# A change to a kernel

A Trainium2 kernel in Tile for eight cores. Each change is traced through the code before it is run; then its result is given, and at the end why.

## The inputs

From the reference program:

~~~python
D_MODEL = 1024
BATCH = 1
SEQ = 512
DEPTH = 1
N_META = 16
D_CONV_GRP = D_MODEL
CONV_WIDTH = 3
CONV_HEADS = 8
SSD_HEADS = 16
SSD_HEAD_DIM = 64
D_SSD = SSD_HEADS * SSD_HEAD_DIM
SSD_GROUPS = 4
D_STATE = 128
SSD_CONV = 4
CHUNK = 128
D_MIX = D_CONV_GRP + D_SSD
SSD_XBC = D_SSD + 2 * SSD_GROUPS * D_STATE
D_IN_PROJ = 3 * D_CONV_GRP + D_SSD + SSD_XBC + SSD_HEADS
N_EXPERTS = 32
TOP_K = 4
D_FF = D_MODEL
SWIGLU_ALPHA = 1.702
SWIGLU_LIMIT = 7.0
MOE_BLOCK = 128
EPS = 1e-5
kernel_name = "hymba_conv_ssd_moe_layer"
_drawn_inputs = setup_float32
def setup_float32(seed: int = 0) -> dict:
    key = jax.random.key(0)
    ks = jax.random.split(key, 24)
    f32 = jnp.float32
    nrm = lambda k, shp, s: jax.random.normal(k, shp, f32) * s
    dt = jnp.exp(jax.random.uniform(ks[9], (DEPTH, SSD_HEADS), f32)
                 * (jnp.log(0.1) - jnp.log(0.001)) + jnp.log(0.001))
    return {
        "x": nrm(ks[0], (BATCH, SEQ, D_MODEL), 1.0),
        "meta_tokens": nrm(ks[1], (N_META, D_MODEL), 1.0),
        "norm_mix_w": 1.0 + nrm(ks[2], (DEPTH, D_MODEL), 0.02),
        "w_in": nrm(ks[3], (DEPTH, D_MODEL, D_IN_PROJ), D_MODEL ** -0.5),
        "conv_short_w": nrm(ks[4], (DEPTH, CONV_WIDTH, D_CONV_GRP), CONV_WIDTH ** -0.5),
        "conv_norm_w": 1.0 + nrm(ks[5], (DEPTH, D_CONV_GRP), 0.02),
        "ssd_conv_w": nrm(ks[6], (DEPTH, SSD_CONV, SSD_XBC), SSD_CONV ** -0.5),
        "ssd_conv_b": nrm(ks[7], (DEPTH, SSD_XBC), 0.01),
        "ssd_dt_bias": dt + jnp.log(-jnp.expm1(-dt)),
        "ssd_a_log": jnp.log(jax.random.uniform(ks[8], (DEPTH, SSD_HEADS), f32, 1.0, 16.0)),
        "ssd_d": 1.0 + nrm(ks[10], (DEPTH, SSD_HEADS), 0.1),
        "ssd_norm_w": 1.0 + nrm(ks[11], (DEPTH, D_SSD), 0.02),
        "w_out": nrm(ks[12], (DEPTH, D_MIX, D_MODEL), D_MIX ** -0.5),
        "norm_ffn_w": 1.0 + nrm(ks[13], (DEPTH, D_MODEL), 0.02),
        "router_w": nrm(ks[14], (DEPTH, D_MODEL, N_EXPERTS), D_MODEL ** -0.5),
        "router_b": nrm(ks[15], (DEPTH, N_EXPERTS), 0.01),
        "w_gate_up": nrm(ks[16], (DEPTH, N_EXPERTS, D_MODEL, 2 * D_FF), D_MODEL ** -0.5),
        "b_gate_up": nrm(ks[17], (DEPTH, N_EXPERTS, 2 * D_FF), 0.01),
        "w_down": nrm(ks[18], (DEPTH, N_EXPERTS, D_FF, D_MODEL), D_FF ** -0.5),
        "b_down": nrm(ks[19], (DEPTH, N_EXPERTS, D_MODEL), 0.01),
        "norm_final_w": 1.0 + nrm(ks[20], (D_MODEL,), 0.02),
    }
def setup_float32(seed=0):
    import zlib
    import numpy as np
    out = dict(_drawn_inputs(seed))
    spreads = {}
    factors = {'b_gate_up': 8.0, 'b_down': 8.0, 'norm_final_w': 2.946}
    for name, (base, spread) in spreads.items():
        noise = np.random.default_rng([zlib.crc32(name.encode()), seed]).standard_normal(out[name].shape)
        drawn = base * np.exp(spread * noise) if base else spread * noise
        out[name] = __import__('jax').numpy.asarray(drawn.astype(out[name].dtype))
    for name, factor in factors.items():
        out[name] = (out[name] * factor).astype(out[name].dtype)
    return out
def setup_inputs():
    return {k: jnp.asarray(v).astype(jnp.bfloat16) for k, v in setup_float32(0).items()}
~~~

## The kernel

This version passes the check below. Parts that the changes do not touch are left out, as marked.

~~~python
from concourse import mybir
import concourse.bass as bass
ALL = ("core_a", "core_b", "hbm")
AF = mybir.ActivationFunctionType
OP = mybir.AluOpType
BF = mybir.dt.bfloat16
F32 = mybir.dt.float32
AX = mybir.AxisListType
ET = mybir.EngineType
EPS = 1e-5
C = 96
NSLOT = 8
LNEXP = "natural_log_exp_and_others"
SILU = "silu_and_others"
DBG = {}
def input_shard_spec():
    return {
        "w_gate_up": (None, ALL, None, None),
        "w_down": (None, ALL, None, None),
        "b_gate_up": (None, ALL, None),
        "b_down": (None, ALL, None),
        "conv_short_w": (None, None, ALL),
        "conv_norm_w": (None, ALL),
        "ssd_norm_w": (None, ALL),
        "ssd_dt_bias": (None, ALL),
        "ssd_a_log": (None, ALL),
        "ssd_d": (None, ALL),
    }
def kernel(tc, ins, outs):
    nc = tc.nc
    out = outs[0]
    V, A, T, G, SP = nc.vector, nc.scalar, nc.tensor, nc.gpsimd, nc.sync
    GROUPS = [list(range(8))]
    pid = nc.partition_id()
    grp = pid // 2
    def dbg(name, ap):
        if name in DBG:
            d = nc.dram_tensor("dbg_" + name, list(ap.shape), ap.dtype)
            SP.dma_start(out=d[tuple(slice(None) for _ in ap.shape)], in_=ap)
    def dep(a, b, why):
        tc.add_manual_dep(a.ins, b.ins.name,
                          mybir.DependencyInfo(mybir.DependencyClass.Sync, mybir.DependencyReason.DATA), reason=why)
    def gather_all(dst, src, stream):
        with tc.collective(replica_groups=GROUPS, shared_outs=[dst], sems=1, stream=stream) as cc:
            inc = cc.remote_dma_broadcast_einops(dst, src, remote_sem=cc.sems[0], repeat="R p f -> S p R f")
            cc.wait_inc(cc.sems[0], inc, acquire=[dst])
    with (
        tc.sbuf_pool(name="keep", bufs=1) as kp,
        tc.sbuf_pool(name="wts", bufs=NSLOT) as wp,
    ):
        hpay = [kp.tile([128, 2, 194], BF, name=f"hpay{i}") for i in range(2)]
        hall = [kp.tile([128, 8, 388], BF, name=f"hall{i}") for i in range(2)]
        vb = kp.tile([128, 72], F32, name="vb")
        rbt = kp.tile([128, 32], BF, name="rbt")
        bdn = kp.tile([4, 1024], BF, name="bdn")
        epsc = kp.tile([128, 1], F32, name="epsc")
        onec = kp.tile([128, 1], F32, name="onec")
        ones = kp.tile([128, 128], BF, name="ones")
        ident = kp.tile([128, 128], BF, name="ident")
        Us = kp.tile([128, 128], BF, name="Us")
        iota1 = kp.tile([128, C], BF, name="iota1")
        esel = kp.tile([4, 4, C], BF, name="esel")
        with (
            tc.sbuf_pool(name="mx", bufs=1) as mp,
            tc.sbuf_pool(name="sp", bufs=2) as sp_,
            tc.psum_pool(name="pm", bufs=2) as pm,
            tc.manual_schedule(engines={ET.Activation}),
        ):
            A.preload_act_table_set(LNEXP)
            X = wp.tile([128, 8192], BF, name="xslot", tag="w")
            W = wp.tile([128, 8192], BF, name="winslot", tag="w")
            xt = X[:, 0:4096].rearrange("p (t d) -> p t d", t=4)
            xn = X[:, 4096:8192].rearrange("p (t d) -> p t d", t=4)
            xm = mp.tile([16, 2, 1024], BF, name="xm", tag="acc")
            rowsA = mp.tile([32, 128], BF, name="rowsA")
            rowsB = mp.tile([72, 128], BF, name="rowsB")
            x2 = ins["x"][0].rearrange("(t p) d -> t p d", p=128)
            for t in range(4):
                SP.dma_start(out=xt[:, t], in_=x2[t])
            SP.dma_start(out=xm[:, 0], in_=ins["meta_tokens"][:, :])
            V.memset(rowsA[:], 0.0)
            A.dma_start(out=rowsA[0:8, :], in_=ins["norm_mix_w"][0].rearrange("(k p) -> k p", p=128))
            w3 = ins["w_in"][0].rearrange("(k p) e -> p k e", p=128)
            offs = {"B": 5120 + grp * 128, "C": 5632 + grp * 128, "xs": 4096 + pid * 128, "z": 3072 + pid * 128,
                    "cx": 2048 + pid * 128, "cc": 1024 + pid * 128, "cb": pid * 128}
            win = {}
# ... lines 87 to 92 left out
            G.memset(ones[:], 1.0)
            G.affine_select(out=ident[:], in_=ones[:], compare_op=OP.is_equal, fill=0.0, base=0,
                            pattern=[[-1, 128]], channel_multiplier=1)
            V.memset(epsc[:], EPS)
            V.memset(onec[:], 1.0)
            for q, off in enumerate([pid * 128, 1024 + grp * 128, 1536 + grp * 128]):
                G.dma_start(out=rowsA[8 + 4 * q:12 + 4 * q, :], in_=ins["ssd_conv_w"][0, :, bass.ds(off, 128)])
                G.dma_start(out=rowsA[20 + q:21 + q, :], in_=ins["ssd_conv_b"][:, bass.ds(off, 128)])
            dtb = mp.tile([128, 2], BF, name="dtb")
            G.dma_start(out=dtb[:], in_=ins["ssd_dt_bias"][0].partition_broadcast(128))
            alog = mp.tile([128, 2], BF, name="alog")
            G.dma_start(out=alog[:], in_=ins["ssd_a_log"][0].partition_broadcast(128))
            U = mp.tile([128, 128], BF, name="U")
            G.affine_select(out=U[:], in_=ones[:], compare_op=OP.is_ge, fill=0.0, base=0,
                            pattern=[[1, 128]], channel_multiplier=-1)
            Ls = mp.tile([128, 128], BF, name="Ls")
            G.affine_select(out=Ls[:], in_=ones[:], compare_op=OP.is_gt, fill=0.0, base=0,
                            pattern=[[-1, 128]], channel_multiplier=1)
            zb = mp.tile([128, 256], BF, name="zb")
            G.memset(zb[:], 0.0)
            NEG = mp.tile([128, 2, 128], BF, name="NEG")
# ... lines 114 to 119 left out
            dcb = mp.tile([128, 1], BF, name="dcb")
            for h in range(2):
                G.dma_start(out=dcb[64 * h:64 * h + 64, :], in_=ins["ssd_d"][0, h:h + 1].partition_broadcast(64))
            wo = mp.tile([128, 16, 128], BF, name="wo")
            SP.dma_start(out=wo[:], in_=ins["w_out"][0].rearrange("(k p) e -> p k e", p=128)[:, :, bass.ds(pid * 128, 128)])
            xcol = mp.tile([128, 4, 128], BF, name="xcol")
            SP.dma_start(out=xcol[:], in_=ins["x"][0].rearrange("(t p) d -> p t d", p=128)[:, :, bass.ds(pid * 128, 128)])
            rwc = mp.tile([128, 32], BF, name="rwc")
# ... lines 128 to 140 left out
            def wload(e, part):
                w = wp.tile([128, 8192], BF, name=f"w{e}_{part}", tag="w")
                if part < 2:
                    w3_ = w[:].rearrange("p (k f) -> p k f", k=4)
                    src = ins["w_gate_up"][0, e].rearrange("(k p) f -> p k f", p=128)[:, 4 * part:4 * part + 4]
                else:
                    w3_ = w[:].rearrange("p (k f) -> p k f", k=8)
                    src = ins["w_down"][0, e].rearrange("(k p) f -> p k f", p=128)
                step = 1 if part < 2 else 2
                for k in range(4):
                    prev.append(SP.dma_start(out=w3_[:, step * k:step * k + step], in_=src[:, step * k:step * k + step]))
# ... lines 152 to 155 left out
            def wnext(n):
                for _ in range(n):
                    wload(*pieces.pop(0))
            wnext(NSLOT - 2)
            va = mp.tile([128, 32], F32, name="va")
            diag = mp.tile([128, 15, 128], BF, name="diag")
            nT = mp.tile([128, 8, 528], BF, name="nT", tag="nT")
            uT = {q: mp.tile([128, 531], BF, name="u_" + q) for q in ("B", "C", "xs")}
            sT = {q: mp.tile([128, 528], BF, name="s_" + q) for q in ("B", "C", "xs")}
            for q in uT:
                V.memset(uT[q][:, 0:3], 0.0)
            cxs = mp.tile([128, 528], BF, name="cxs", tag="cxs")
            uc = mp.tile([128, 530], BF, name="uc")
            V.memset(uc[:, 0:2], 0.0)
            cbs = mp.tile([128, 512], BF, name="cbs")
            zs = mp.tile([128, 512], BF, name="zs")
            pva = pm.tile([128, 32], BF, name="pva", tag="tr")
            T.transpose(pva[:, 0:8], rowsA[0:8, :], ident[0:8, 0:8])
            V.tensor_copy(va[:, 0:8], pva[:, 0:8])
            ss = mp.tile([128, 5], F32, name="ss")
            rs = mp.tile([128, 5], F32, name="rs")
            tiles = [(1, xt[:, 0], xn[:, 0], 128, 16), (0, xm[:, 0], xm[:, 1], 16, 0)] + \
                    [(t + 1, xt[:, t], xn[:, t], 128, 16 + 128 * t) for t in range(1, 4)]
            for i, x_, xn_, P, off in tiles:
                A.activation(out=xn_, in_=x_, func=AF.Square, accum_out=ss[:P, i:i + 1])
                A.activation(out=rs[:P, i:i + 1], in_=ss[:P, i:i + 1], func=AF.Ln, scale=1.0 / 1024, bias=epsc[:P])
                A.activation(out=rs[:P, i:i + 1], in_=rs[:P, i:i + 1], func=AF.Exp, scale=-0.5)
                V.tensor_scalar(out=xn_, in0=x_, scalar1=rs[:P, i:i + 1], scalar2=None, op0=OP.mult)
                pt = pm.tile([128, 8, 128], BF, name="pt", tag="tr")
                for k in range(8):
                    T.transpose(pt[:, k, 0:P], xn_[:, 128 * k:128 * k + 128], ident[:P, :P])
                V.tensor_tensor(out=nT[:, :, off:off + P], in0=pt[:, :, 0:P],
                                in1=va[:, 0:8].unsqueeze(2).to_broadcast([128, 8, P]), op=OP.mult)
            dbg("nT", nT[:])
            halves = [(0, 272), (272, 528)]
            def proj(nme, lo, hi):
                ps = pm.tile([128, 512], F32, name="ps_" + nme, tag="pj")
                for k in range(8):
                    T.matmul(ps[:, 0:hi - lo], win[nme][:, k], nT[:, k, lo:hi], start=(k == 0), stop=(k == 7))
                return ps
            def conv(nme, q, lo, hi):
                ps = pm.tile([128, 512], F32, name="pc_" + nme, tag="pj")
                for k in range(4):
                    T.matmul(ps[:, 0:hi - lo], diag[:, 4 * q + k], uT[nme][:, lo + k:hi + k], start=(k == 0), stop=(k == 3))
                A.activation(out=sT[nme][:, lo:hi], in_=ps[:, 0:hi - lo], func=AF.Silu, bias=va[:, 20 + q:21 + q])
            lo, hi = halves[0]
            for nme in ("B", "C", "xs"):
                ps = proj(nme, lo, hi)
                A.copy(uT[nme][:, 3 + lo:3 + hi], ps[:, 0:hi - lo])
            pdt = pm.tile([128, 5, 2], F32, name="pdt", tag="pd", bufs=1)
            for i, x_, xn_, P, off in tiles:
                for k in range(8):
                    T.matmul(pdt[:P, i, :], nT[:, k, off:off + P], wdt[:, k, :], start=(k == 0), stop=(k == 7))
            dtr = mp.tile([128, 5, 2], F32, name="dtr")
# ... lines 210 to 212 left out
            dta = mp.tile([128, 5, 2], F32, name="dta")
            V.scalar_tensor_tensor(out=dta[:], in0=dtr[:], scalar=-1.0, in1=dtr[:], op0=OP.mult, op1=OP.min)
            aexp = mp.tile([128, 2], F32, name="aexp")
# ... lines 216 to 218 left out
            dt1 = mp.tile([128, 5, 2], F32, name="dt1")
            V.scalar_tensor_tensor(out=dt1[:], in0=dtr[:], scalar=0.0, in1=dta[:], op0=OP.max, op1=OP.add)
            dt = mp.tile([128, 5, 2], F32, name="dt")
# ... lines 222 to 224 left out
            da = mp.tile([128, 5, 2], F32, name="da")
            V.scalar_tensor_tensor(out=da[:], in0=dt[:], scalar=-1.0, in1=aexp[:].unsqueeze(1).to_broadcast([128, 5, 2]),
                                   op0=OP.mult, op1=OP.mult)
            dah = mp.tile([128, 5, 2], BF, name="dah")
            V.tensor_copy(dah[:], da[:])
            dal = mp.tile([128, 5, 2], BF, name="dal")
            V.tensor_tensor(out=dal[:], in0=da[:], in1=dah[:], op=OP.subtract)
            dabh = mp.tile([128, 8, 128], BF, name="dabh", tag="d1")
            V.tensor_copy(dabh[:], dah[:, 1:5].rearrange("p c h -> p (c h)").unsqueeze(2).to_broadcast([128, 8, 128]))
            dabl = mp.tile([128, 8, 128], BF, name="dabl", tag="d2")
            V.tensor_copy(dabl[:], dal[:, 1:5].rearrange("p c h -> p (c h)").unsqueeze(2).to_broadcast([128, 8, 128]))
            pcol = pm.tile([128, 2, 10], F32, name="pcol", tag="pd", bufs=1)
            dhf, dlf = dah[:].rearrange("p c h -> p (c h)"), dal[:].rearrange("p c h -> p (c h)")
            T.matmul(pcol[:, 0], U[:], dhf, start=True, stop=False)
            T.matmul(pcol[:, 0], U[:], dlf, start=False, stop=True)
            T.matmul(pcol[:, 1], Ls[:], dhf, start=True, stop=False)
            T.matmul(pcol[:, 1], Ls[:], dlf, start=False, stop=True)
            nacs = mp.tile([128, 10], F32, name="nacs")
            V.tensor_scalar(out=nacs[:], in0=pcol[:, 0], scalar1=-1.0, scalar2=None, op0=OP.mult)
            dte = mp.tile([128, 5, 2], F32, name="dte")
            A.activation(out=dte[:].rearrange("p c h -> p (c h)"), in_=pcol[:, 1], func=AF.Exp)
            V.tensor_tensor(out=dte[:], in0=dte[:], in1=dt[:], op=OP.mult)
            eab = mp.tile([128, 4, 2, 2, 128], BF, name="eab")
            for c in range(1, 5):
                pab = pm.tile([128, 2, 2, 128], F32, name="pab", tag="sm")
                for h in range(2):
                    i = 2 * (c - 1) + h
                    T.matmul(pab[:, 0, h], dabh[:, i], U[:], start=True, stop=False)
                    T.matmul(pab[:, 0, h], dabl[:, i], U[:], start=False, stop=True)
                for h in range(2):
                    i = 2 * (c - 1) + h
                    T.matmul(pab[:, 1, h], dabh[:, i], U[:], start=True, stop=False)
                    T.matmul(pab[:, 1, h], dabl[:, i], U[:], start=False, stop=False)
                    T.matmul(pab[:, 1, h], ident[:], NEG[:, h], start=False, stop=True)
                A.activation(out=eab[:, c - 1, 0], in_=pab[:, 0], func=AF.Exp)
                for h in range(2):
                    A.activation(out=eab[:, c - 1, 1, h], in_=pab[:, 1, h], func=AF.Exp, bias=nacs[:, 2 * c + h:2 * c + h + 1])
            dbg("dt", dt[:])
            pva2 = pm.tile([128, 32], BF, name="pva2", tag="tr")
            T.transpose(pva2[:], rowsA[:], ident[0:32, 0:32])
            V.tensor_copy(va[:, 8:32], pva2[:, 8:32])
            for q in range(3):
                for k in range(4):
                    i = 4 * q + k
                    V.tensor_scalar(out=diag[:, i], in0=ident[:], scalar1=va[:, 8 + i:9 + i], scalar2=None, op0=OP.mult)
            A.preload_act_table_set(SILU)
            for q, nme in enumerate(("xs", "B", "C")):
                conv(nme, q, *halves[0])
            lo, hi = halves[1]
            for nme in ("B", "C", "xs"):
                ps = proj(nme, lo, hi)
                A.copy(uT[nme][:, 3 + lo:3 + hi], ps[:, 0:hi - lo])
            for q, nme in enumerate(("xs", "B", "C")):
                conv(nme, q, *halves[1])
            for lo, hi in halves:
                ps = proj("z", lo, hi)
                l2 = max(lo, 16)
                A.activation(out=zs[:, l2 - 16:hi - 16], in_=ps[:, l2 - lo:hi - lo], func=AF.Silu)
            A.preload_act_table_set(LNEXP)
            for i in range(12, 15):
                V.tensor_scalar(out=diag[:, i], in0=ident[:], scalar1=va[:, 11 + i:12 + i], scalar2=None, op0=OP.mult)
            dcf = mp.tile([128, 1], F32, name="dcf")
            V.tensor_copy(dcf[:], dcb[:])
            py = pm.tile([128, 512], F32, name="py", tag="py", bufs=1)
            st = mp.tile([128, 128], F32, name="st")
            ysp = [mp.tile([128, 260], BF, name=f"ysp{i}") for i in range(2)]
            ysall = mp.tile([128, 2, 8, 260], BF, name="ysall", tag="nT")
            ycp = mp.tile([128, 512], BF, name="ycp")
            ycall = mp.tile([128, 8, 512], BF, name="ycall")
            stb_box = [None]
            def chunk(c):
                lo, P = (0, 16) if c == 0 else (16 + 128 * (c - 1), 128)
                stb = stb_box[0]
                ptx = pm.tile([128, 2, 128], BF, name="ptx", tag="tr")
                T.transpose(ptx[:P, 0], sT["xs"][:, lo:lo + P], ident[:])
                px3 = ptx[:P, 0].rearrange("s (h p) -> s h p", h=2)
                if c < 4:
                    xdd = sp_.tile([128, 2, 64], BF, name="xdd")
                    bsb = sp_.tile([128, 128], BF, name="bsb")
                    T.transpose(ptx[:P, 1], sT["B"][:, lo:lo + P], ident[:])
                    A.copy(bsb[:P], ptx[:P, 1])
                    V.tensor_tensor(out=xdd[:P], in0=px3, in1=dte[:P, c].unsqueeze(2).to_broadcast([P, 2, 64]), op=OP.mult)
                    pst = pm.tile([128, 128], F32, name="pst", tag="sm")
                    T.matmul(pst[:], bsb[:P], xdd[:P].rearrange("s h p -> s (h p)"), start=True, stop=True)
                if c > 0:
                    xdt = sp_.tile([128, 2, 64], BF, name="xdt")
                    V.tensor_tensor(out=xdt[:P], in0=px3, in1=dt[:P, c].unsqueeze(2).to_broadcast([P, 2, 64]), op=OP.mult)
                    pcb = pm.tile([128, 128], F32, name="pcb", tag="sm")
                    T.matmul(pcb[:], sT["B"][:, lo:lo + 128], sT["C"][:, lo:lo + 128], start=True, stop=True)
                    M = sp_.tile([128, 2, 128], BF, name="M")
                    V.tensor_tensor(out=M[:], in0=eab[:, c - 1, 1], in1=pcb[:].unsqueeze(1).to_broadcast([128, 2, 128]), op=OP.mult)
                    Cs = sp_.tile([128, 2, 128], BF, name="Cs")
                    V.tensor_tensor(out=Cs[:], in0=eab[:, c - 1, 0], in1=sT["C"][:, lo:lo + 128].unsqueeze(1).to_broadcast([128, 2, 128]), op=OP.mult)
                    yo = 128 * (c - 1)
                    for h in range(2):
                        o = py[64 * h:64 * h + 64, yo:yo + 128]
                        T.matmul(o, xdt[:, h], M[:, h], start=True, stop=False)
                        T.matmul(o, stb[:, 64 * h:64 * h + 64], Cs[:, h], start=False, stop=True)
                if c < 4:
                    stb = sp_.tile([128, 128], BF, name="stb")
                    if c == 0:
                        V.tensor_copy(st[:], pst[:])
                    else:
                        for h in range(2):
                            s_ = slice(64 * h, 64 * h + 64)
                            V.scalar_tensor_tensor(out=st[:, s_], in0=st[:, s_], scalar=eab[:, c - 1, 0, h, 127:128], in1=pst[:, s_],
                                                   op0=OP.mult, op1=OP.add)
                    V.tensor_copy(stb[:], st[:])
                    stb_box[0] = stb
            def gated(i):
                lo = 256 * i
                y2 = mp.tile([128, 256], F32, name=f"y2_{i}", tag="d1")
                V.scalar_tensor_tensor(out=y2[:], in0=sT["xs"][:, 16 + lo:272 + lo], scalar=dcf[:], in1=py[:, lo:lo + 256], op0=OP.mult, op1=OP.add)
                yz = sp_.tile([128, 256], BF, name="yz")
                V.tensor_tensor(out=yz[:], in0=y2[:], in1=zs[:, lo:lo + 256], op=OP.mult)
                V.tensor_scalar(out=ysp[i][:, 0:256], in0=yz[:], scalar1=va[:, 27:28], scalar2=None, op0=OP.mult)
                sq = sp_.tile([128, 256], BF, name="sq")
                A.activation(out=sq[:], in_=yz[:], func=AF.Square)
                psq = pm.tile([128, 2], F32, name="psq", tag="sm")
                for t in range(2):
                    T.matmul(psq[:, t:t + 1], sq[:, 128 * t:128 * t + 128], ones[:, 0:1], start=True, stop=True)
                pay = ysp[i][:, 256:260].rearrange("p (t j) -> p t j", j=2)
                V.tensor_copy(pay[:, :, 0], psq[:])
                V.tensor_tensor(out=pay[:, :, 1], in0=psq[:], in1=pay[:, :, 0], op=OP.subtract)
                gather_all(ysall[:, i], ysp[i][:], f"ys{i}")
            for c in range(3):
                chunk(c)
            gated(0)
            for lo, hi in halves:
                ps = proj("cx", lo, hi)
                A.copy(cxs[:, lo:hi], ps[:, 0:hi - lo])
                ps = proj("cc", lo, hi)
                V.tensor_tensor(out=uc[:, 2 + lo:2 + hi], in0=ps[:, 0:hi - lo], in1=cxs[:, lo:hi], op=OP.mult)
                ps = proj("cb", lo, hi)
                l2 = max(lo, 16)
                A.copy(cbs[:, l2 - 16:hi - 16], ps[:, l2 - lo:hi - lo])
            for c in range(3, 5):
                chunk(c)
            pcv = pm.tile([128, 512], F32, name="pcv", tag="pj")
            for k in range(3):
                T.matmul(pcv[:], diag[:, 12 + k], uc[:, 16 + k:528 + k], start=(k == 0), stop=(k == 2))
            yc = mp.tile([128, 512], BF, name="yc")
            V.tensor_tensor(out=yc[:], in0=pcv[:], in1=cbs[:], op=OP.mult)
            sqc = mp.tile([128, 512], BF, name="sqc", tag="cxs")
            A.activation(out=sqc[:], in_=yc[:], func=AF.Square)
            psc = pm.tile([128, 512], F32, name="psc", tag="pj")
            T.matmul(psc[:], ones[:], sqc[:], start=True, stop=True)
            ln = mp.tile([128, 512], F32, name="ln", tag="d2")
            A.activation(out=ln[:], in_=psc[:], func=AF.Ln, scale=1.0 / 128, bias=epsc[:])
            A.activation(out=ln[:], in_=ln[:], func=AF.Exp, scale=-0.5)
            V.scalar_tensor_tensor(out=ycp[:], in0=yc[:], scalar=va[:, 26:27], in1=ln[:], op0=OP.mult, op1=OP.mult)
            gather_all(ycall[:], ycp[:], "yc")
            gated(1)
            dbg("ycp", ycp[:]); dbg("ysp0", ysp[0][:])
            pvb = pm.tile([128, 72], BF, name="pvb", tag="tr")
            T.transpose(pvb[:], rowsB[:], ident[0:72, 0:72])
            V.tensor_copy(vb[:], pvb[:])
            acc = mp.tile([128, 4, 128], F32, name="acc", tag="acc")
            for i in range(2):
                pcw = pm.tile([128, 2, 128], F32, name="pcw", tag="pd", bufs=1)
                for t2 in range(2):
                    t = 2 * i + t2
                    for k in range(8):
                        T.matmul(pcw[:, t2], ycall[:, k, 128 * t:128 * t + 128], wo[:, k], start=(k == 0), stop=(k == 7))
                V.tensor_tensor(out=acc[:, 2 * i:2 * i + 2], in0=pcw[:], in1=xcol[:, 2 * i:2 * i + 2], op=OP.add)
                sg = sp_.tile([128, 4, 2], F32, name="sg")
                V.tensor_reduce(out=sg[:], in_=ysall[:, i, :, 256:260].rearrange("p (g r) (t j) -> p g t r j", r=2, j=2),
                                axis=AX.XY, op=OP.add)
                rg = sp_.tile([128, 4, 2], F32, name="rg")
                A.activation(out=rg[:], in_=sg[:], func=AF.Ln, scale=1.0 / 256, bias=epsc[:])
                A.activation(out=rg[:], in_=rg[:], func=AF.Exp, scale=-0.5)
                hp = hpay[i]
                hsq = sp_.tile([128, 2], F32, name="hsq")
                sqj = sp_.tile([128, 128], BF, name="sqj")
                pht = pm.tile([128, 2, 128], BF, name="pht", tag="tr")
                hT = sp_.tile([128, 2, 128], BF, name="hT")
                plg = pm.tile([128, 2, 32], F32, name="plg", tag="sm")
                for t2 in range(2):
                    t = 2 * i + t2
                    pw = pm.tile([128, 4, 128], F32, name="pw", tag="pj")
                    for g in range(4):
                        for r in range(2):
                            k = 2 * g + r
                            T.matmul(pw[:, g], ysall[:, i, k, 128 * t2:128 * t2 + 128], wo[:, 8 + k], start=(r == 0), stop=(r == 1))
                    for g in range(4):
                        o = hp[:, t2, 0:128] if g == 3 else acc[:, t]
                        V.scalar_tensor_tensor(out=o, in0=pw[:, g], scalar=rg[:, g, t2:t2 + 1], in1=acc[:, t], op0=OP.mult, op1=OP.add)
                    T.transpose(pht[:, t2], hp[:, t2, 0:128], ident[:])
                    V.tensor_scalar(out=hT[:, t2], in0=pht[:, t2], scalar1=va[:, 28:29], scalar2=None, op0=OP.mult)
                    A.activation(out=sqj[:], in_=hp[:, t2, 0:128], func=AF.Square, accum_out=hsq[:, t2:t2 + 1])
                    T.matmul(plg[:, t2], hT[:, t2], rwc[:], start=True, stop=True)
                V.tensor_copy(hp[:, :, 160], hsq[:])
                V.tensor_tensor(out=hp[:, :, 193], in0=hsq[:], in1=hp[:, :, 160], op=OP.subtract)
                V.tensor_copy(hp[:, :, 128:160], plg[:])
                V.tensor_tensor(out=hp[:, :, 161:193], in0=plg[:], in1=hp[:, :, 128:160], op=OP.subtract)
                gather_all(hall[i][:], hp[:].rearrange("p t f -> p (t f)"), f"h{i}")
            dbg("hpay0", hpay[0][:])
        with tc.sbuf_pool(name="moe", bufs=1) as ep:
            wfin = ep.tile([32, 1024], BF, name="wfin")
            G.dma_start(out=wfin[:], in_=ins["norm_final_w"][:].partition_broadcast(32))
            hv = [hall[i][:].rearrange("p r (t f) -> p r t f", t=2) for i in range(2)]
            gl = ep.tile([128, 4, 4], F32, name="gl")
            mk = ep.tile([128, 4, 4], BF, name="mk")
            rsf = ep.tile([128, 4], F32, name="rsf")
            S = ep.tile([128, 4, 4, C], BF, name="S")
            gm = ep.tile([128, 4, 32], F32, name="gm")
            lg = ep.tile([128, 4, 32], F32, name="lg")
            m8 = ep.tile([128, 4, 8], F32, name="m8")
            nm = ep.tile([128, 4], F32, name="nm")
            gs = ep.tile([128, 4], F32, name="gs")
            with tc.psum_pool(name="pr", bufs=2) as pr:
                for i in range(2):
                    pl = pr.tile([128, 2, 33], F32, name="pl", tag="pl")
# ... lines 438 to 458 left out
                ppos = pr.tile([128, 4, 4], F32, name="ppos", tag="pos", bufs=1)
# ... lines 460 to 462 left out
                posm = ep.tile([128, 4, 4], F32, name="posm")
                V.scalar_tensor_tensor(out=posm[:], in0=ppos[:], scalar=1.0, in1=mk[:], op0=OP.add, op1=OP.mult)
            A.preload_act_table_set(SILU)
            g17 = ep.tile([128, 4, 4], F32, name="g17")
# ... lines 467 to 471 left out
            ST = ep.tile([C, 4, 4, 128], BF, name="ST")
            ysb = [ep.tile([C, 1024], BF, name=f"ysb{e}") for e in range(4)]
            part = [ep.tile([128, 2, 1024], BF, name=f"part{i}") for i in range(2)]
# ... lines 475 to 479 left out
            ):
                def combine(es, base):
                    n = 0
                    for t in range(4):
                        for hf in range(2):
                            o = part[t // 2][:, t % 2, 512 * hf:512 * hf + 512]
                            ps = pyy.tile([128, 512], F32, name="pcomb", tag="y")
# ... lines 487 to 499 left out
                for e in range(4):
                    xg = ew.tile([128, 8, C], BF, name="xg")
                    for dq in range(2):
                        px = pq.tile([128, 4, C], F32, name="px", tag="q")
# ... lines 504 to 508 left out
                    Ge = ew.tile([128, 4, C], BF, name="Ge")
# ... lines 510 to 512 left out
                    pst2 = pq.tile([C, 4, 128], BF, name="pst2", tag="q")
# ... lines 514 to 517 left out
                    gl_ = ew.tile([128, 8, C], BF, name="gl_")
                    ln_ = ew.tile([128, 8, C], BF, name="ln_")
                    for fq in range(2):
                        for which in range(2):
                            hps = ph.tile([128, 4, C], F32, name="hps", tag="h")
# ... lines 523 to 535 left out
                    sg_ = ew.tile([128, 8, C], BF, name="sg_")
                    A.activation(out=sg_[:], in_=gl_[:], func=AF.Silu, scale=1.702)
                    V.tensor_scalar(out=ln_[:], in0=ln_[:], scalar1=7.0, scalar2=-7.0, op0=OP.min, op1=OP.max)
                    act = ew.tile([128, 8, C], BF, name="act")
                    V.scalar_tensor_tensor(out=act[:].rearrange("p a c -> p (a c)"), in0=ln_[:].rearrange("p a c -> p (a c)"), scalar=1.0,
                                           in1=sg_[:].rearrange("p a c -> p (a c)"), op0=OP.add, op1=OP.mult)
                    for hf in range(2):
                        yps = pyy.tile([C, 512], F32, name="yps", tag="y")
# ... lines 544 to 559 left out
            moe = [ep.tile([32, 1024], BF, name=f"moe{i}") for i in range(2)]
            fo = [ep.tile([32, 1024], BF, name=f"fo{i}") for i in range(2)]
            s3 = [ep.tile([32, 1], F32, name=f"s3{i}") for i in range(2)]
            fall = [ep.tile([128, 2, 1024], BF, name=f"fall{i}") for i in range(2)]
# ... lines 564 to 579 left out
~~~

## The check

Each version is built for the chip and then run in the instruction-level simulator with its race detector on. The run must end, and the outputs must be finite and agree with the reference within bounds. A version can fail by a data race, a semaphore race, a deadlock, NaN or inf, wrong values, a read of memory that it has not written, or a refusal by the build. The simulator fills memory that was never written with NaN and refuses most reads of bytes that still belong to an earlier tile. Tile gives a tile its slot at its first write; tiles of one tag take their slots in the order in which the code first writes them, while other ready work may be reordered; a deadlock over slots is found when the kernel is built. The race detector takes semaphore waits and drains, with what follows from them, as order. Queue order serves between TensorE's matmuls and transposes, except in the row-tile case below; on another engine it does not order a compute instruction's write after an earlier compute instruction's read, whatever the distance. It also counts as data races, when nothing orders them, two engines on one PSUM bank and 32-partition quadrant, reads included; two matmuls from different row tiles of one tiling mode into one bank and quadrant; and two Pool instructions in which different Q7 cores both read or both write the same 16 partitions, the cores being counted from each operand's start partition. A wait on an engine's compute instruction covers its earlier compute instructions. Most reads of SBUF or PSUM bytes last written under another tensor's name are refused, padding included.

## Change 1, to the kernel above

~~~diff
--- before.py
+++ after.py
@@ -5,6 +5,7 @@
 OP = mybir.AluOpType
 BF = mybir.dt.bfloat16
 F32 = mybir.dt.float32
+FH = mybir.dt.float16
 AX = mybir.AxisListType
 ET = mybir.EngineType
 EPS = 1e-5
@@ -49,7 +50,6 @@
         tc.sbuf_pool(name="wts", bufs=NSLOT) as wp,
     ):
         hpay = [kp.tile([128, 2, 194], BF, name=f"hpay{i}") for i in range(2)]
-        hall = [kp.tile([128, 8, 388], BF, name=f"hall{i}") for i in range(2)]
         vb = kp.tile([128, 72], F32, name="vb")
         rbt = kp.tile([128, 32], BF, name="rbt")
         bdn = kp.tile([4, 1024], BF, name="bdn")
@@ -70,8 +70,9 @@
             X = wp.tile([128, 8192], BF, name="xslot", tag="w")
             W = wp.tile([128, 8192], BF, name="winslot", tag="w")
             xt = X[:, 0:4096].rearrange("p (t d) -> p t d", t=4)
-            xn = X[:, 4096:8192].rearrange("p (t d) -> p t d", t=4)
+            xn = X[:, 4096:8192].bitcast(FH).rearrange("p (t d) -> p t d", t=4)
             xm = mp.tile([16, 2, 1024], BF, name="xm", tag="acc")
+            id16 = mp.tile([128, 128], FH, name="id16")
             rowsA = mp.tile([32, 128], BF, name="rowsA")
             rowsB = mp.tile([72, 128], BF, name="rowsB")
             x2 = ins["x"][0].rearrange("(t p) d -> t p d", p=128)
@@ -93,6 +94,7 @@
             G.memset(ones[:], 1.0)
             G.affine_select(out=ident[:], in_=ones[:], compare_op=OP.is_equal, fill=0.0, base=0,
                             pattern=[[-1, 128]], channel_multiplier=1)
+            V.tensor_copy(id16[:], ident[:])
             V.memset(epsc[:], EPS)
             V.memset(onec[:], 1.0)
             for q, off in enumerate([pid * 128, 1024 + grp * 128, 1536 + grp * 128]):
@@ -159,31 +161,31 @@
             wnext(NSLOT - 2)
             va = mp.tile([128, 32], F32, name="va")
             diag = mp.tile([128, 15, 128], BF, name="diag")
-            nT = mp.tile([128, 8, 528], BF, name="nT", tag="nT")
-            uT = {q: mp.tile([128, 531], BF, name="u_" + q) for q in ("B", "C", "xs")}
-            sT = {q: mp.tile([128, 528], BF, name="s_" + q) for q in ("B", "C", "xs")}
+            nT = mp.tile([128, 8, 528], FH, name="nT", tag="nT")
+            uT = {q: mp.tile([128, 531], FH, name="u_" + q) for q in ("B", "C", "xs")}
+            sT = {q: mp.tile([128, 528], FH, name="s_" + q) for q in ("B", "C", "xs")}
             for q in uT:
                 V.memset(uT[q][:, 0:3], 0.0)
-            cxs = mp.tile([128, 528], BF, name="cxs", tag="cxs")
-            uc = mp.tile([128, 530], BF, name="uc")
+            cxs = mp.tile([128, 528], FH, name="cxs", tag="cxs")
+            uc = mp.tile([128, 530], FH, name="uc")
             V.memset(uc[:, 0:2], 0.0)
-            cbs = mp.tile([128, 512], BF, name="cbs")
-            zs = mp.tile([128, 512], BF, name="zs")
+            cbs = mp.tile([128, 512], FH, name="cbs")
+            zs = mp.tile([128, 512], FH, name="zs")
             pva = pm.tile([128, 32], BF, name="pva", tag="tr")
             T.transpose(pva[:, 0:8], rowsA[0:8, :], ident[0:8, 0:8])
             V.tensor_copy(va[:, 0:8], pva[:, 0:8])
             ss = mp.tile([128, 5], F32, name="ss")
             rs = mp.tile([128, 5], F32, name="rs")
-            tiles = [(1, xt[:, 0], xn[:, 0], 128, 16), (0, xm[:, 0], xm[:, 1], 16, 0)] + \
+            tiles = [(1, xt[:, 0], xn[:, 0], 128, 16), (0, xm[:, 0], xm[:, 1].bitcast(FH), 16, 0)] + \
                     [(t + 1, xt[:, t], xn[:, t], 128, 16 + 128 * t) for t in range(1, 4)]
             for i, x_, xn_, P, off in tiles:
                 A.activation(out=xn_, in_=x_, func=AF.Square, accum_out=ss[:P, i:i + 1])
                 A.activation(out=rs[:P, i:i + 1], in_=ss[:P, i:i + 1], func=AF.Ln, scale=1.0 / 1024, bias=epsc[:P])
                 A.activation(out=rs[:P, i:i + 1], in_=rs[:P, i:i + 1], func=AF.Exp, scale=-0.5)
                 V.tensor_scalar(out=xn_, in0=x_, scalar1=rs[:P, i:i + 1], scalar2=None, op0=OP.mult)
-                pt = pm.tile([128, 8, 128], BF, name="pt", tag="tr")
+                pt = pm.tile([128, 8, 128], FH, name="pt", tag="tr")
                 for k in range(8):
-                    T.transpose(pt[:, k, 0:P], xn_[:, 128 * k:128 * k + 128], ident[:P, :P])
+                    T.transpose(pt[:, k, 0:P], xn_[:, 128 * k:128 * k + 128], id16[:P, :P])
                 V.tensor_tensor(out=nT[:, :, off:off + P], in0=pt[:, :, 0:P],
                                 in1=va[:, 0:8].unsqueeze(2).to_broadcast([128, 8, P]), op=OP.mult)
             dbg("nT", nT[:])
@@ -244,7 +246,7 @@
             dte = mp.tile([128, 5, 2], F32, name="dte")
             A.activation(out=dte[:].rearrange("p c h -> p (c h)"), in_=pcol[:, 1], func=AF.Exp)
             V.tensor_tensor(out=dte[:], in0=dte[:], in1=dt[:], op=OP.mult)
-            eab = mp.tile([128, 4, 2, 2, 128], BF, name="eab")
+            eab = kp.tile([128, 4, 2, 2, 128], FH, name="eab", tag="hall0")
             for c in range(1, 5):
                 pab = pm.tile([128, 2, 2, 128], F32, name="pab", tag="sm")
                 for h in range(2):
@@ -287,33 +289,33 @@
             V.tensor_copy(dcf[:], dcb[:])
             py = pm.tile([128, 512], F32, name="py", tag="py", bufs=1)
             st = mp.tile([128, 128], F32, name="st")
-            ysp = [mp.tile([128, 260], BF, name=f"ysp{i}") for i in range(2)]
-            ysall = mp.tile([128, 2, 8, 260], BF, name="ysall", tag="nT")
-            ycp = mp.tile([128, 512], BF, name="ycp")
-            ycall = mp.tile([128, 8, 512], BF, name="ycall")
+            ysp = [mp.tile([128, 260], FH, name=f"ysp{i}") for i in range(2)]
+            ysall = mp.tile([128, 2, 8, 260], FH, name="ysall", tag="nT")
+            ycp = mp.tile([128, 512], FH, name="ycp")
+            ycall = mp.tile([128, 8, 512], FH, name="ycall")
             stb_box = [None]
             def chunk(c):
                 lo, P = (0, 16) if c == 0 else (16 + 128 * (c - 1), 128)
                 stb = stb_box[0]
-                ptx = pm.tile([128, 2, 128], BF, name="ptx", tag="tr")
-                T.transpose(ptx[:P, 0], sT["xs"][:, lo:lo + P], ident[:])
+                ptx = pm.tile([128, 2, 128], FH, name="ptx", tag="tr")
+                T.transpose(ptx[:P, 0], sT["xs"][:, lo:lo + P], id16[:])
                 px3 = ptx[:P, 0].rearrange("s (h p) -> s h p", h=2)
                 if c < 4:
-                    xdd = sp_.tile([128, 2, 64], BF, name="xdd")
-                    bsb = sp_.tile([128, 128], BF, name="bsb")
-                    T.transpose(ptx[:P, 1], sT["B"][:, lo:lo + P], ident[:])
+                    xdd = sp_.tile([128, 2, 64], FH, name="xdd")
+                    bsb = sp_.tile([128, 128], FH, name="bsb")
+                    T.transpose(ptx[:P, 1], sT["B"][:, lo:lo + P], id16[:])
                     A.copy(bsb[:P], ptx[:P, 1])
                     V.tensor_tensor(out=xdd[:P], in0=px3, in1=dte[:P, c].unsqueeze(2).to_broadcast([P, 2, 64]), op=OP.mult)
                     pst = pm.tile([128, 128], F32, name="pst", tag="sm")
                     T.matmul(pst[:], bsb[:P], xdd[:P].rearrange("s h p -> s (h p)"), start=True, stop=True)
                 if c > 0:
-                    xdt = sp_.tile([128, 2, 64], BF, name="xdt")
+                    xdt = sp_.tile([128, 2, 64], FH, name="xdt")
                     V.tensor_tensor(out=xdt[:P], in0=px3, in1=dt[:P, c].unsqueeze(2).to_broadcast([P, 2, 64]), op=OP.mult)
                     pcb = pm.tile([128, 128], F32, name="pcb", tag="sm")
                     T.matmul(pcb[:], sT["B"][:, lo:lo + 128], sT["C"][:, lo:lo + 128], start=True, stop=True)
-                    M = sp_.tile([128, 2, 128], BF, name="M")
+                    M = sp_.tile([128, 2, 128], FH, name="M")
                     V.tensor_tensor(out=M[:], in0=eab[:, c - 1, 1], in1=pcb[:].unsqueeze(1).to_broadcast([128, 2, 128]), op=OP.mult)
-                    Cs = sp_.tile([128, 2, 128], BF, name="Cs")
+                    Cs = sp_.tile([128, 2, 128], FH, name="Cs")
                     V.tensor_tensor(out=Cs[:], in0=eab[:, c - 1, 0], in1=sT["C"][:, lo:lo + 128].unsqueeze(1).to_broadcast([128, 2, 128]), op=OP.mult)
                     yo = 128 * (c - 1)
                     for h in range(2):
@@ -321,7 +323,7 @@
                         T.matmul(o, xdt[:, h], M[:, h], start=True, stop=False)
                         T.matmul(o, stb[:, 64 * h:64 * h + 64], Cs[:, h], start=False, stop=True)
                 if c < 4:
-                    stb = sp_.tile([128, 128], BF, name="stb")
+                    stb = sp_.tile([128, 128], FH, name="stb")
                     if c == 0:
                         V.tensor_copy(st[:], pst[:])
                     else:
@@ -335,7 +337,7 @@
                 lo = 256 * i
                 y2 = mp.tile([128, 256], F32, name=f"y2_{i}", tag="d1")
                 V.scalar_tensor_tensor(out=y2[:], in0=sT["xs"][:, 16 + lo:272 + lo], scalar=dcf[:], in1=py[:, lo:lo + 256], op0=OP.mult, op1=OP.add)
-                yz = sp_.tile([128, 256], BF, name="yz")
+                yz = sp_.tile([128, 256], FH, name="yz")
                 V.tensor_tensor(out=yz[:], in0=y2[:], in1=zs[:, lo:lo + 256], op=OP.mult)
                 V.tensor_scalar(out=ysp[i][:, 0:256], in0=yz[:], scalar1=va[:, 27:28], scalar2=None, op0=OP.mult)
                 sq = sp_.tile([128, 256], BF, name="sq")
@@ -343,9 +345,7 @@
                 psq = pm.tile([128, 2], F32, name="psq", tag="sm")
                 for t in range(2):
                     T.matmul(psq[:, t:t + 1], sq[:, 128 * t:128 * t + 128], ones[:, 0:1], start=True, stop=True)
-                pay = ysp[i][:, 256:260].rearrange("p (t j) -> p t j", j=2)
-                V.tensor_copy(pay[:, :, 0], psq[:])
-                V.tensor_tensor(out=pay[:, :, 1], in0=psq[:], in1=pay[:, :, 0], op=OP.subtract)
+                V.tensor_copy(ysp[i][:, 256:260].bitcast(F32), psq[:])
                 gather_all(ysall[:, i], ysp[i][:], f"ys{i}")
             for c in range(3):
                 chunk(c)
@@ -363,7 +363,7 @@
             pcv = pm.tile([128, 512], F32, name="pcv", tag="pj")
             for k in range(3):
                 T.matmul(pcv[:], diag[:, 12 + k], uc[:, 16 + k:528 + k], start=(k == 0), stop=(k == 2))
-            yc = mp.tile([128, 512], BF, name="yc")
+            yc = mp.tile([128, 512], FH, name="yc")
             V.tensor_tensor(out=yc[:], in0=pcv[:], in1=cbs[:], op=OP.mult)
             sqc = mp.tile([128, 512], BF, name="sqc", tag="cxs")
             A.activation(out=sqc[:], in_=yc[:], func=AF.Square)
@@ -379,7 +379,14 @@
             pvb = pm.tile([128, 72], BF, name="pvb", tag="tr")
             T.transpose(pvb[:], rowsB[:], ident[0:72, 0:72])
             V.tensor_copy(vb[:], pvb[:])
+            rwf = mp.tile([128, 32], F32, name="rwf")
+            V.tensor_scalar(out=rwf[:], in0=rwc[:], scalar1=va[:, 28:29], scalar2=None, op0=OP.mult)
+            rwh = mp.tile([128, 32], BF, name="rwh")
+            V.tensor_copy(rwh[:], rwf[:])
+            rwl = mp.tile([128, 32], BF, name="rwl")
+            V.tensor_tensor(out=rwl[:], in0=rwf[:], in1=rwh[:], op=OP.subtract)
             acc = mp.tile([128, 4, 128], F32, name="acc", tag="acc")
+            hall = [kp.tile([128, 8, 388], BF, name=f"hall{i}", tag=f"hall{i}") for i in range(2)]
             for i in range(2):
                 pcw = pm.tile([128, 2, 128], F32, name="pcw", tag="pd", bufs=1)
                 for t2 in range(2):
@@ -388,16 +395,17 @@
                         T.matmul(pcw[:, t2], ycall[:, k, 128 * t:128 * t + 128], wo[:, k], start=(k == 0), stop=(k == 7))
                 V.tensor_tensor(out=acc[:, 2 * i:2 * i + 2], in0=pcw[:], in1=xcol[:, 2 * i:2 * i + 2], op=OP.add)
                 sg = sp_.tile([128, 4, 2], F32, name="sg")
-                V.tensor_reduce(out=sg[:], in_=ysall[:, i, :, 256:260].rearrange("p (g r) (t j) -> p g t r j", r=2, j=2),
-                                axis=AX.XY, op=OP.add)
+                sgv = ysall[:, i, :, 256:260].bitcast(F32).rearrange("p (g r) t -> p g r t", r=2)
+                V.tensor_tensor(out=sg[:], in0=sgv[:, :, 0], in1=sgv[:, :, 1], op=OP.add)
                 rg = sp_.tile([128, 4, 2], F32, name="rg")
                 A.activation(out=rg[:], in_=sg[:], func=AF.Ln, scale=1.0 / 256, bias=epsc[:])
                 A.activation(out=rg[:], in_=rg[:], func=AF.Exp, scale=-0.5)
                 hp = hpay[i]
                 hsq = sp_.tile([128, 2], F32, name="hsq")
                 sqj = sp_.tile([128, 128], BF, name="sqj")
-                pht = pm.tile([128, 2, 128], BF, name="pht", tag="tr")
-                hT = sp_.tile([128, 2, 128], BF, name="hT")
+                pht = pm.tile([128, 2, 128], FH, name="pht", tag="tr")
+                h16 = sp_.tile([128, 2, 128], FH, name="h16")
+                hT = sp_.tile([128, 2, 128], FH, name="hT")
                 plg = pm.tile([128, 2, 32], F32, name="plg", tag="sm")
                 for t2 in range(2):
                     t = 2 * i + t2
@@ -407,12 +415,14 @@
                             k = 2 * g + r
                             T.matmul(pw[:, g], ysall[:, i, k, 128 * t2:128 * t2 + 128], wo[:, 8 + k], start=(r == 0), stop=(r == 1))
                     for g in range(4):
-                        o = hp[:, t2, 0:128] if g == 3 else acc[:, t]
+                        o = h16[:, t2] if g == 3 else acc[:, t]
                         V.scalar_tensor_tensor(out=o, in0=pw[:, g], scalar=rg[:, g, t2:t2 + 1], in1=acc[:, t], op0=OP.mult, op1=OP.add)
-                    T.transpose(pht[:, t2], hp[:, t2, 0:128], ident[:])
-                    V.tensor_scalar(out=hT[:, t2], in0=pht[:, t2], scalar1=va[:, 28:29], scalar2=None, op0=OP.mult)
-                    A.activation(out=sqj[:], in_=hp[:, t2, 0:128], func=AF.Square, accum_out=hsq[:, t2:t2 + 1])
-                    T.matmul(plg[:, t2], hT[:, t2], rwc[:], start=True, stop=True)
+                    A.copy(hp[:, t2, 0:128], h16[:, t2])
+                    T.transpose(pht[:, t2], h16[:, t2], id16[:])
+                    V.tensor_copy(hT[:, t2], pht[:, t2])
+                    A.activation(out=sqj[:], in_=h16[:, t2], func=AF.Square, accum_out=hsq[:, t2:t2 + 1])
+                    T.matmul(plg[:, t2], hT[:, t2], rwh[:], start=True, stop=False)
+                    T.matmul(plg[:, t2], hT[:, t2], rwl[:], start=False, stop=True)
                 V.tensor_copy(hp[:, :, 160], hsq[:])
                 V.tensor_tensor(out=hp[:, :, 193], in0=hsq[:], in1=hp[:, :, 160], op=OP.subtract)
                 V.tensor_copy(hp[:, :, 128:160], plg[:])
~~~

### Trace

1. The diff, hunk by hunk.
   - `FH` is added.
   - The early `hall` pair leaves `kp`.
   - `xn` becomes an fp16 view of `X[:, 4096:8192]`; `id16` (256 B) is new in `mp` and is copied from `ident`.
   - `nT`, `uT`, `sT`, `cxs`, `uc`, `cbs`, `zs` become fp16. `pt` becomes an fp16 PSUM tile and its transposes use `id16`.
   - `eab` moves from `mp` to `kp`, tag `hall0`, in fp16.
   - `ysp`, `ysall`, `ycp`, `ycall`, `yc`, `yz` and the chunk tiles become fp16.
   - The two-part bf16 `pay` becomes one fp32 write into `ysp[i][:, 256:260]`.
   - `rwf`, `rwh`, `rwl` are new. `hall` is created after `acc`, with tags `hall0` and `hall1`.
   - `sg` is now an add of two fp32 views. `h16` is new; the router product is two matmuls; `hp` gets an `A.copy`.

2. fp16 view of `X`. `X[:, 4096:8192].bitcast(FH)` keeps 2-byte elements, so `xn[:, t]` covers the same 2048 bytes per partition. `A.activation(out=xn_, ... Square ...)` and then `V.tensor_scalar(out=xn_ ...)` write all 1024 columns before `T.transpose` reads them, all under the name `X`. `xm[:, 1].bitcast(FH)` is the same with P = 16. A squared normal value near 25 is far below 65504.

3. Transposes. The Trainium skill's PSUM page says a transpose writes the input dtype uncast and two 2-byte slots at a time. For `pt[:, k, 0:P]`, P is 128 or 16: even, unit step, starting at k*256 bytes, so each pair is an aligned word. Input, `id16` and `pt` are all fp16. In `chunk`, `ptx[:P, 0]` and `ptx[:P, 1]` have 128 columns and fp16 on both sides. `pht` is the same with `h16`. The transposes of `rowsA` and `rowsB` keep bf16 `ident` with bf16 tiles. `id16` is written by `V.tensor_copy(id16[:], ident[:])`, after the Pool `affine_select`; that dependency is through a tile and is tracked.

4. Matmul operands. `win` (bf16) meets `nT` (fp16), `diag` meets `uT`, `ycall` meets `wo`, and `hT` meets `rwh`. Both sides are 16-bit floats in SBUF, with fp32 output. The Trainium skill does not say that the two formats may differ in one matmul, nor that they may not. This stays a small open risk of a build refusal.

5. Range. `eab[.., 0]` is the exponential of a cumulative sum of negative `da`, so at most 1. `eab[.., 1]` adds `NEG` (the lines that fill it are left out) and the bias `nacs`; on unmasked pairs the exponent is not positive. `stb` holds a decayed state copied from fp32 `st`, of moderate size. `ysp`, `ycp` and `h16` are also moderate, and fp16 has more mantissa than bf16. No overflow appears. The scalar `eab[:, c - 1, 0, h, 127:128]` is an fp16 pointer scalar, which the skill's Vector scalar-operand page lists as read exactly.

6. Can `hall[0]` land on `eab` while `eab` is still read? The slot is the larger of 4*2*2*128*2 = 4096 B and 8*388*2 = 6208 B, with one buffer. First writes in code order: `eab` by the exponentials, then `hall[0]` by the first `gather_all(hall[i][:] ...)`. The last `eab` readers are the Vector `M` and `Cs` products of `chunk(4)`, as `chunk(4)` skips the state update (`c < 4`). Those precede `hall[0]` in code, so its first write must await the release of `eab`.
   A remote core writes here too. `gather_all` declares `shared_outs=[dst]`, and a collective's ready signals are what its peers wait for, so a peer's broadcast follows the local release. A cycle? `eab`'s release needs only local work, such as the chunks, `gated(0)` and the earlier projections, none of which needs a `hall` gather. No cycle forms. `hall[1]` has a tag alone.

7. Who reads `hall`? `hv` in the `moe` block, after the gathers. The broadcast fills [128, 8, 388], and every column of `hp` has a writer: 0:128 from `A.copy`, 128:160, 160, 161:193 and 193 from Vector. `kp` outlives `mx`, and `X = wp.tile(...)` likewise allocates from an outer pool inside `mx`.

8. The fp32 sums. `ysp[i][:, 256:260].bitcast(F32)` starts at byte 512 and holds two fp32 values, matching `psq` [128, 2]. In `ysall` a block is 520 B and a half is 4160 B, both multiples of 4, so the view is aligned. `sgv` is [128, 4, 2, 2]; `sgv[:, :, 0]` and `sgv[:, :, 1]` are [128, 4, 2], adding r = 0 and r = 1 as the former XY reduction did. Both inputs start at partition 0, in the same quadrant.
   Does the broadcast, declared fp16, damage these bytes? Source and destination are both fp16, so it is a plain copy without a cast. About one low half in 32 would look like an fp16 NaN or inf. No arithmetic instruction reads those columns as fp16: `T.matmul(pw[:, g], ysall[:, i, k, 128 * t2:...])` stops at column 255. The only danger is a finiteness test on the copied elements, which the printed lines do not show.

9. Router. `rwf` reads `va[:, 28:29]`, written by `V.tensor_copy(va[:, 8:32], ...)`, and `rwc`, whose load is left out. Scaling a row of `rwc` by the per-channel weight equals the former scaling of `hT`, whose partitions are those channels. `rwh` plus `rwl` restores fp32 closely. In PSUM, `plg[:, 0]` gets `start=True, stop=False` and then `start=False, stop=True`; only later does `plg[:, 1]` start and clear the bank's bits. The first group is complete by then.

10. Scalar order in the tail. The Activation queue is manual: Ln, Exp, then per t2 `A.copy(hp...)` and Square. Each needs `h16[:, t2]`, whose Vector writers need `rg` (already made) and `pw`. Nothing waits on a later Activation instruction. The copy needs no special function table. `h16` has two buffers and two uses.

11. Space. `eab` removes 4096 B from `mp` without enlarging `hall0`. The additions are `id16` 256, `rwf` 128, `rwh` 64, `rwl` 64 and `h16` 2*512 B, or 1536 B. The total falls.

12. Weighing. No certain fault was found. The riskiest new access is the remote write of `hall[0]` over `eab`'s slot, closed by `shared_outs=[dst]` in `gather_all` together with the one-buffer tag. Lesser doubts are the fp32 bytes carried through an fp16 broadcast and the mixed 16-bit matmul operands. The forecast is a pass, with higher precision than before.

Verdict before the run: it passes the check (chance of passing: 71 in 100).

### Result

The version produced NaN or inf.

~~~text
concourse.bass_interp.WorkerFailure: Worker process crashed during simulation: 3 (exit code 1), 4 (exit code 1), 5 (exit code 1), 6 (exit code 1), 7 (exit code 1), 8 (exit code 1)
Worker 3 raised bass_rust.NonfiniteError: ysp0_594 has 10 nan elements, 0.030048076923076924%
(The other workers' errors are in this exception's `raised`, and on stderr.)
~~~

## Trying a fix

Step 8 found this danger: `ysp0` has 128 * 260 = 33280 elements, and 10 of them are the printed percentage. They fit fp32 low halves from `psq`. A repair needs 16-bit parts finite as fp16, in both `ysp` tiles, and a matching `sg` reduction.

~~~diff
--- before.py
+++ after.py
@@ -346,5 +346,7 @@
                 for t in range(2):
                     T.matmul(psq[:, t:t + 1], sq[:, 128 * t:128 * t + 128], ones[:, 0:1], start=True, stop=True)
-                V.tensor_copy(ysp[i][:, 256:260].bitcast(F32), psq[:])
+                pay = ysp[i][:, 256:260].bitcast(BF).rearrange("p (t j) -> p t j", j=2)
+                V.tensor_copy(pay[:, :, 0], psq[:])
+                V.tensor_tensor(out=pay[:, :, 1], in0=psq[:], in1=pay[:, :, 0], op=OP.subtract)
                 gather_all(ysall[:, i], ysp[i][:], f"ys{i}")
             for c in range(3):
@@ -396,6 +398,6 @@
                 V.tensor_tensor(out=acc[:, 2 * i:2 * i + 2], in0=pcw[:], in1=xcol[:, 2 * i:2 * i + 2], op=OP.add)
                 sg = sp_.tile([128, 4, 2], F32, name="sg")
-                sgv = ysall[:, i, :, 256:260].bitcast(F32).rearrange("p (g r) t -> p g r t", r=2)
-                V.tensor_tensor(out=sg[:], in0=sgv[:, :, 0], in1=sgv[:, :, 1], op=OP.add)
+                V.tensor_reduce(out=sg[:], in_=ysall[:, i, :, 256:260].bitcast(BF).rearrange("p (g r) (t j) -> p g t r j", r=2, j=2),
+                                axis=AX.XY, op=OP.add)
                 rg = sp_.tile([128, 4, 2], F32, name="rg")
                 A.activation(out=rg[:], in_=sg[:], func=AF.Ln, scale=1.0 / 256, bias=epsc[:])
~~~

A bf16 bit pattern looks like an fp16 NaN or inf only from magnitude 2^121 up, so both parts of each sum pass as fp16. The pair carries about 16 bits, as in the passing kernel, and no tile grows. The old fault stopped the run early: the gathers, the reuse of `eab`'s slot by `hall[0]` and the new router product remain untested. They make the main risk. Chance of passing: 80 in 100.

The patched version passed the check.

The run confirms that bf16 parts in `ysp` and `ysall` end the non-finite report; the `sg` reduction was not tested alone, and the patched version was not run on a chip. The patch only quiets the check, since the fp32 bytes did no harm to the arithmetic. It gives up the fp32 payload, about 16 bits of each sum instead of 24. "A repair needs 16-bit parts finite as fp16" holds only for a send declared as fp16.

## Why change 1 failed

The rule comes from the message and the stated check: elements are tested for NaN in the declared fp16 format, whatever the bytes mean. The message names no instruction; the likely trigger is the send `gather_all(ysall[:, i], ysp[i][:], ...)`.

Before the change, `ysp` was a bf16 tile and `pay` held real bf16 numbers, head and remainder, so its bytes matched the declared dtype.

On a chip only the checker objects: the gather moves bytes between equal dtypes, the sums are read back as fp32, and the matmuls stop at column 255.

The trace in hindsight. Step 8 met the fault and did not follow it through. It set "a finiteness test on the copied elements" aside because the printed lines do not show one, but the stated check fails a version for NaN or inf. The send reads `ysp[i][:]`, all 260 columns, as fp16. Each tile holds 256 low halves, and one in 32 of them gives about 8, so a hit was close to certain on each core. Step 12 reduced this to a lesser doubt and ranked the `hall0` overlay above it.

Step 4's doubt about a build refusal for mixed 16-bit operands ended with the build, since the failing version reached simulation; the patched version keeps those operands and passes. It also keeps the `eab` and `hall[0]` overlay of step 6. The 1536 B of step 11 recounts correctly.

To carry over. When fp32 values are packed into a 16-bit float tile through a bitcast and the whole tile is then sent, count how many halves decode as NaN or inf in the dtype the send reads. A payload whose parts are finite in that dtype avoids this checker error, at the cost of the bits that the parts do not carry.
